# A change to a kernel

A Trainium2 kernel in raw Bass. Each change is traced through the code before it is run; then its result is given, and at the end why.

## The inputs

From the reference program:

~~~python
D_MODEL = 1024
BATCH = 1
SEQ = 1024
DEPTH = 1
DEC_BATCH = 8
DEC_SEQ = 8
PAST_LEN = 1024
PAGE_SIZE = 128
D_MIX = D_MODEL
HEAD_DIM = 64
H_GLA = (3 * D_MIX) // (8 * HEAD_DIM)
GLA_DK = HEAD_DIM // 2
GLA_DV = HEAD_DIM
GLA_LR = 16
GLA_GATE_NORM = 16.0
GLA_CHUNK = 64
GLA_W = H_GLA * GLA_DV
POOL_WIDTH = D_MIX // 4
POOL_WINDOWS = (2, 4, 8, 16)
POOL_GROUP = POOL_WIDTH // 4
POOL_HIST = 16 - 1
H_FOX = (3 * D_MIX) // (8 * HEAD_DIM)
FOX_W = H_FOX * HEAD_DIM
Q_BLOCK = 128
N_META = 16
EPS = 1e-6
SPLIT_SIZES = (H_GLA * GLA_DK, H_GLA * GLA_DK, GLA_W, GLA_LR, GLA_W,
               POOL_WIDTH, POOL_WIDTH,
               FOX_W, FOX_W, FOX_W, H_FOX, FOX_W)
D_IN = sum(SPLIT_SIZES)
SPLIT_IDX = tuple(sum(SPLIT_SIZES[:i + 1]) for i in range(len(SPLIT_SIZES) - 1))
kernel_name = "hymba_gla_pool_fox_step"
_drawn_inputs = setup_inputs
def setup_inputs(seed: int = 0) -> dict:
    key = jax.random.key(seed)
    ks = jax.random.split(key, 24)
    n_pages = PAST_LEN // PAGE_SIZE
    n_used = DEC_BATCH * n_pages
    n_phys = (n_used * 5) // 4
    nrm = jax.random.normal
    page_table = jax.random.permutation(ks[0], n_phys)[:n_used].reshape(DEC_BATCH, n_pages).astype(jnp.int32)
    fox_bias_base = jnp.linspace(1.0, 4.0, H_FOX)[None, :]
    return {
        "x_prompt": nrm(ks[1], (BATCH, SEQ, D_MODEL), jnp.float32),
        "x_sample": nrm(ks[2], (DEC_BATCH, DEC_SEQ, D_MODEL), jnp.float32),
        "cache_fox_k": nrm(ks[3], (DEPTH, n_phys, PAGE_SIZE, H_FOX, HEAD_DIM), jnp.float32),
        "cache_fox_v": nrm(ks[4], (DEPTH, n_phys, PAGE_SIZE, H_FOX, HEAD_DIM), jnp.float32),
        "cache_fox_logf": jax.nn.log_sigmoid(2.0 + 0.5 * nrm(ks[5], (DEPTH, n_phys, PAGE_SIZE, H_FOX), jnp.float32)),
        "state_gla": 0.5 * nrm(ks[6], (DEPTH, DEC_BATCH, H_GLA, GLA_DK, GLA_DV), jnp.float32),
        "state_pool": nrm(ks[7], (DEPTH, DEC_BATCH, POOL_HIST, POOL_WIDTH), jnp.float32),
        "page_table": page_table,
        "meta_tokens": nrm(ks[8], (N_META, D_MODEL), jnp.float32),
        "norm_pre": 1.0 + 0.05 * nrm(ks[9], (DEPTH, D_MODEL), jnp.float32),
        "norm_post": 1.0 + 0.05 * nrm(ks[10], (DEPTH, D_MODEL), jnp.float32),
        "w_in": nrm(ks[11], (DEPTH, D_MODEL, D_IN), jnp.float32) * D_MODEL ** -0.5,
        "gla_w_up": nrm(ks[12], (DEPTH, GLA_LR, H_GLA * GLA_DK), jnp.float32) * GLA_LR ** -0.5,
        "gla_b_gate": 0.1 * nrm(ks[13], (DEPTH, H_GLA * GLA_DK), jnp.float32),
        "gla_norm": 1.0 + 0.05 * nrm(ks[14], (DEPTH, GLA_DV), jnp.float32),
        "pool_w": nrm(ks[15], (DEPTH, 4, POOL_GROUP, POOL_GROUP), jnp.float32) * POOL_GROUP ** -0.5,
        "pool_scale": 1.0 + 0.1 * nrm(ks[16], (DEPTH, POOL_WIDTH), jnp.float32),
        "fox_b_f": fox_bias_base + 0.3 * nrm(ks[17], (DEPTH, H_FOX), jnp.float32),
        "w_out": nrm(ks[18], (DEPTH, D_MIX, D_MODEL), jnp.float32) * D_MIX ** -0.5,
    }
def setup_inputs(seed=0):
    import zlib
    import numpy as np
    out = dict(_drawn_inputs(seed))
    spreads = {}
    factors = {'cache_fox_logf': 3.956}
    for name, (base, spread) in spreads.items():
        noise = np.random.default_rng([zlib.crc32(name.encode()), seed]).standard_normal(out[name].shape)
        drawn = base * np.exp(spread * noise) if base else spread * noise
        out[name] = __import__('jax').numpy.asarray(drawn.astype(out[name].dtype))
    for name, factor in factors.items():
        out[name] = (out[name] * factor).astype(out[name].dtype)
    return out
~~~

## The kernel

This version passes the check below. Parts that the changes do not touch are left out, as marked.

~~~python
from contextlib import ExitStack
import concourse.bass as bass
from concourse import mybir
F32 = mybir.dt.float32
F32R = mybir.dt.float32r
BF16 = mybir.dt.bfloat16
I32 = mybir.dt.int32
ALU = mybir.AluOpType
ACT = mybir.ActivationFunctionType
AX = mybir.AxisListType
P = 128
D = 1024
KT = D // P
SEQ, NMETA = 1024, 16
NB, TS = 8, 8
LP = NMETA + SEQ
NS = NB * TS
NT = LP + NS
TH = NT // 3
NTILE = SEQ // P
# ... lines 21 to 23 left out
PAGE, NPAGE = 128, 8
PAST = PAGE * NPAGE
HIST = 15
CH = 64
# ... lines 28 to 46 left out
C_FK, C_FV, C_GG, C_PG, C_FG = 9, 14, 17, 20, 22
# ... lines 48 to 50 left out
GBLOCKS = [(NMETA + P * j, P) for j in range(NTILE)] + [(LP, NS), (0, NMETA)]
PIECES = [(NMETA, SLOT), (NMETA + SLOT, SLOT), (NMETA + 2 * SLOT, NT - NMETA - 2 * SLOT)]
def side_jobs():
# ... lines 54 to 61 left out
    for j in range(NTILE):
        if j:
            gla += [("out", j - 1)]
        gla += [("scores", j), ("state", 2 * j + 1), ("state", 2 * j + 2)]
    gla += [("sample_scores",), ("out", 7), ("sample_out",), ("sample_state", 0), ("sample_state", 1)]
    for c in range(4):
        s[9 + c] = gla[len(gla) * c // 4:len(gla) * (c + 1) // 4]
    s[13] = [("meansq", i, q) for i in range(3) for q in range(3)]
    s[14] = [("k_rows", t) for t in range(9)]
    s[16] = [("fv_rows", t) for t in range(9)]
    return s
STEPS = {1: (1, 10), 4: (2, 24), 5: (17, 24), 6: (14, 24), 8: (12, 24), 13: (8, 20), 14: (12, 24), 16: (6, 24)}
SIDE = side_jobs()
def p1_chunks(j):
    m = NMETA + P * (j + 1)
    n = -(-m // 512)
    edges = [(m * i // n + 15) // 16 * 16 for i in range(n)] + [m]
    return list(zip(edges[:-1], edges[1:]))
HALF = 512
P1_UNITS = [(j, c) for j in range(NTILE) for c in range(len(p1_chunks(j)))]
P2_UNITS = [(half, b) for half in range(2) for b in range(5 if half == 0 else 9)]
SAMPLE_THIRDS = [(0, 344), (344, 688), (688, 1024)]
def p2_shape(half, b):
    lo = NMETA + HALF * half
# ... lines 86 to 104 stand in the diff
        c0, c1 = p1_chunks(j)[c]
        return (c1 - c0) / 600 + 0.1
    for j, c in P1_UNITS:
        steps.append(([("S", ("P1", 0, j, c))], p1_cost(j, c), 0.0))
# ... lines 109 to 151 stand in the diff
        behind_samples += given == len(samples)
        if behind_samples > WO_BEHIND and k < KT:
            order.append(("W", k))
            if k:
                order.append(("X", k - 1))
            k += 1
        elif k == KT and n == len(steps) - 5:
            order.append(("X", KT - 1))
            order.append(("Y", ("proj", PROJ[0])))
        elif n == len(steps) - 2:
            order.append(("Y", ("proj", PROJ[1])))
    assert given == len(samples) and k == KT
    order.append(("V", behind))
    for n, t in enumerate(PROJ):
        if n >= 2:
            order.append(("Y", ("proj", t)))
        if n:
            order.append(("E", ("proj", PROJ[n - 1])))
        order.append(("S", ("proj", t)))
        if n == 0:
            order.append(("R", ("sum", 2, 1)))
    return order + [("E", ("proj", PROJ[-1]))]
# ... lines 174 to 176 left out
RING = [k for c in range(NCHUNK) for k in SIDE[c]] + [k for t, k in PLAN if t == "R"]
RI = {k: i for i, k in enumerate(RING)}
NSIDE = sum(len(SIDE[c]) for c in range(NCHUNK))
SUSERS = [k for t, k in PLAN if t == "S"]
SF = {k: i for i, k in enumerate(SUSERS)}
def slot_of(user):
    return SF[user] % 2
P1S = [k for k in SUSERS if k[0] == "P1"]
P2S = [k[1:] for k in SUSERS if k[0] == "P2"]
P2I = {k: i for i, k in enumerate(P2S)}
FULL2 = [k for k in P2S if k[2] > 0]
def adds_upto(p, half, b):
    return sum(k[2] > 0 for k in P2S[:P2I[p, half, b] + 1])
def build(nc, a, o):
    with ExitStack() as ctx:
        def sb(name, shape, dt=F32):
            return ctx.enter_context(nc.sbuf_tensor(name, shape, dt))
        def sem(name):
            return ctx.enter_context(nc.semaphore(name))
        YF = sb("YF", [P, 14 * NT])
        Y = YF[:, 0:8 * NT].rearrange("p (s t) -> p s t", t=NT)
        QK = YF[:, 8 * NT:14 * NT].rearrange("p (s t) -> p s t", t=NT)
        xrows = YF[:, 0:9 * D].rearrange("p (t n) -> p t n", n=D)
        VR = sb("VR", [P, 10, 384])
        ident = sb("ident", [P, P])
        identb = sb("identb", [P, P], BF16)
        causal = sb("causal", [P, CH])
        causal_s = sb("causal_s", [NS, NS])
        same_seq = sb("same_seq", [NS, NB])
        page_before = sb("page_before", [NS, NS])
        mask_T = sb("mask_T", [P, P], BF16)
        sel = sb("sel", [P, P], BF16)
        ones_k = sb("ones_k", [P, HD])
        nf_col = sb("nf_col", [P, 9, H])
        pmax = sb("pmax", [P, NTILE, 2, 3])
        nm, nm_r = sb("nm", [P, NTILE, 2]), sb("nm_r", [P, NTILE, 2])
        smax = sb("smax", [96, 2, 3])
        mask_neg = sb("mask_neg", [P, P], BF16)
        pick_q = sb("pick_q", [TS, 96], BF16)
        mask_new = sb("mask_new", [TS, TS], BF16)
        block_mean = sb("block_mean", [P, P])
        pool_w = sb("pool_w", [P, 2, P])
        small = sb("small", [P, 44])
        gpre = small[:, 0:8]
        bgate = small[:, 8:10]
        gnorm = small[:, 10:11]
        pscale = small[:, 11:13]
        eps = small[:, 13:14]
        one = small[:, 14:15]
        ssq = small[:, 15:24]
        nmax = small[:, 24:30]
        rsum = small[:, 30:34]
        rinv = small[:, 34:38]
        zstat = small[:, 38:40]
        zvar = small[:, 24:25]
        head_of = small[:, 40:44]
        ebend = sb("ebend", [P, 2, 25])
        gstate = sb("gstate", [P, 3, 2, DV])
        logf_t = sb("logf_t", [P, 9, H])
        f_sum = sb("f_sum", [H, NS])
        f_last = sb("f_last", [H, NB])
        q_odd = sb("q_odd", [P, H * P])
        ptab = sb("ptab", [1, NB * NPAGE], I32)
        pidx = sb("pidx", [NB * NPAGE, 1], I32)
        PS = ctx.enter_context(nc.psum_tensor("PS", [P, 8, 512], F32))
# ... lines 242 to 248 left out
        _, kpage, pagesB, kT, sprob, q_diag, sprobT0, junk, n3, PT, acc, m3, rec = stage(
# ... lines 250 to 254 left out
        wol_a, _, yh0, yl0, yh1, yl1, xres, zout, woh, wol_b, gpost = stage(
# ... lines 256 to 260 left out
        _, wuh, wul, _, low_h, low_l = stage(
            ("pad_c", [P, 2 * NT], F32), ("wuh", [P, GW], F32R), ("wul", [P, GW], F32R),
            ("pad_d", [P, 2 * NT - 2 * GW], F32), ("low_h", [P, NT], F32R), ("low_l", [P, NT], F32R))
        wo_raw_a, _, wo_raw_b = stage(("wo_raw_a", [P, 6, D], F32), ("pad_b", [P, 6 * NT + 8 * D], F32),
# ... lines 265 to 289 left out
        gstate_s = QK[:, 5, 0:2 * H * DV].rearrange("p (j h v) -> p j h v", j=2, h=H)
        es = QK[:, 5, 2 * H * DV:2 * H * DV + 2 * H]
        es_all = QK[:, 5, 2 * H * DV + 2 * H:2 * H * DV + 2 * H + NB * H].rearrange("p (a i) -> p a i", i=4)
        q_seq = VR[:, 9, :].rearrange("p (h t) -> p h t", h=H)
        k_out = RA[:, 0:9 * 384].rearrange("p (t n) -> p t n", n=384)
        gtmp = [E[:, 4, :], E[:, 5, :]]
        gate_parts = [(E[:, 0, :], E[:, 2, :]), (E[0:64 + H, 1, :], E[0:64 + H, 3, :])]
        squares = RA[:, 3 * D:4 * D]
        rstd, refine = RA[:, 4 * D:4 * D + 9], RA[:, 4 * D + 9:4 * D + 18]
        sprobT = [sprobT0[:, :, :], RA[:, 5 * NT:5 * NT + 9 * 96].rearrange("p (g q) -> p g q", q=96)]
        v_new = q_odd[0:TS, :].rearrange("p (a n) -> p a n", a=2)
        s_rows = VR[0:96, 9, 0:P]
        nf_d = nc.dram_tensor("minus_F", [NB, H, PAST + TS], F32, kind="Internal").ap()
        nfp_d = nc.dram_tensor("minus_Fp", [H, LP], F32, kind="Internal").ap()
        d_x = [sem(f"d_x{t}") for t in range(9)]
        d_gpre, d_const, d_poolw = sem("d_gpre"), sem("d_const"), sem("d_poolw")
        d_w = [sem("d_w0"), sem("d_w1")]
        d_hist, d_idx, d_lf, d_ptab = sem("d_hist"), sem("d_idx"), sem("d_lf"), sem("d_ptab")
        d_nf, d_fl, d_s0 = sem("d_nf"), sem("d_fl"), sem("d_s0")
        d_out = sem("d_out")
        d_pool_out, d_state_out, d_k_out = sem("d_pool_out"), sem("d_state_out"), sem("d_k_out")
        d_k, d_v = [sem(f"d_k{g}") for g in range(NPAGE)], [sem("d_v0"), sem("d_v1")]
        d_nfs, d_nfp, d_nfq = sem("d_nfs"), sem("d_nfp"), sem("d_nfq")
        d_bias = [sem("d_bias0"), sem("d_bias1")]
        d_wo = [sem(f"d_wo{k}") for k in range(KT)]
        d_post, d_xres, d_y = sem("d_post"), sem("d_xres"), sem("d_y")
        consts_set, pool_step = sem("consts_set"), sem("pool_step")
        wz = sem("wz")
        sq_done, rms_done, xs_done = sem("sq_done"), sem("rms_done"), sem("xs_done")
        xt_full, xhi_done, xlo_done = sem("xt_full"), sem("xhi_done"), sem("xlo_done")
        wg_done, whi_done, wlo_done = sem("wg_done"), sem("whi_done"), sem("wlo_done")
        low_high = sem("low_high")
        wup_zero, d_wup, wup_sel, wup_high, wup_low = (
            sem("wup_zero"), sem("d_wup"), sem("wup_sel"), sem("wup_high"), sem("wup_low"))
        in_full = sem("in_full")
        in_free = [sem("in_free0"), sem("in_free1")]
        ring_full = sem("ring_full")
        ring_free = [sem("ring_free0"), sem("ring_free1")]
        ring3_free = [sem(f"ring3_free{i}") for i in range(3)]
        s_full = sem("s_full")
        s_free = [sem("s_free0"), sem("s_free1")]
        act_step, dve_step = sem("act_step"), sem("dve_step")
        abs_done, ln_done, b_done, e_done, kd_sub, kd_exp = (
            sem("abs_done"), sem("ln_done"), sem("b_done"), sem("e_done"), sem("kd_sub"), sem("kd_exp"))
        negF_done, lf_full, lf_low = sem("negF_done"), sem("lf_full"), sem("lf_low")
        p1_done, pmax_low, n3_zero, n3_done = sem("p1_done"), sem("pmax_low"), sem("n3_zero"), sem("n3_done")
        exp_done, pv_done, acc_even = sem("exp_done"), sem("pv_done"), sem("acc_even")
        acc_odd = sem("acc_odd")
        o_free, rec_done, y_fin = sem("o_free"), sem("rec_done"), sem("y_fin")
        page_scanned, fnew_done = sem("page_scanned"), sem("fnew_done")
        kb_moved = sem("kb_moved")
        qheads_done = sem("qheads_done")
        pool_done, kdseq_done, s0_scaled = sem("pool_done"), sem("kdseq_done"), sem("s0_scaled")
# ... lines 343 to 359 left out
        def ring_take(pe, key):
            n, free, before = place(key)
            if before:
                pe.wait_ge(free, before)
# ... lines 364 to 371 left out
        def drained(eng, key):
            _, free, before = place(key)
            eng.wait_ge(free, before + 1)
# ... lines 375 to 385 left out
        def s_head(user, i):
            return PS[:, 2 * slot_of(user) + i, :]
        def s_taken(pe, user):
            if SF[user] < 2:
                return
            last = SUSERS[SF[user] - 2]
            if last[0] == "P1":
                pe.wait_ge(p1_done, P1S.index(last) + 1)
            elif last[0] == "P2":
                pe.wait_ge(exp_done, 2 * P2I[last[1:]] + 2)
            else:
                s_emptied(pe, last)
# ... lines 398 to 401 left out
        def head_rows(h):
            return slice(DK * (h % 4), DK * (h % 4) + DK)
        def group_rows(h):
            return slice(0, P) if h < 4 else slice(0, 64)
# ... lines 406 to 416 left out
        def acc_add(eng, unit, i, done):
            p, half, b = unit
            q0, n, w = p2_shape(half, b)
            lo = NMETA + HALF * half
            at = q0 - lo
            eng.wait_ge(exp_done, 2 * P2I[unit] + i + 1)
            eng.wait_ge(pv_done, P2I[p, half, 0] + 1)
            before = adds_upto(*unit) - 1
            if before:
                eng.wait_ge(done, before)
            mine = acc[0:w, half, i, at:at + n]
            eng.tensor_tensor(mine, mine, pt_buffer(unit)[0:w, i, 0:n], ALU.add).then_inc(done, 1)
# ... lines 429 to 432 left out
        def x_halves(i):
            t = XORDER[i]
            for half in range(2):
                ks = slice(4 * half, 4 * half + 4)
                src = PS[:, (6, 1)[i % 2] + half, :].rearrange("p (k t) -> p k t", t=P)
                yield 2 * i + half + 1, [(src[:, :, r0:r1], (slice(0, P), ks, slice(col, col + r1 - r0)))
# ... lines 439 to 452 left out
        for c in range(NCHUNK):
            W_COUNT.append((W_COUNT[c - 2] if c >= 2 else 0) + 16 * len(CHUNKS[c]))
        @block.sync
        def _(sp):
# ... lines 457 to 553 left out
            def store_rows(which, src, t, done):
                dp, ds = (o["fox_" + which + x].rearrange("z b t h d -> (z b t) (h d)") for x in "ps")
                if t < NTILE:
                    sp.dma_start(dp[P * t:P * t + P], src[:, t, :]).then_inc(done, 16)
                else:
                    sp.dma_start(dp[P * t:LP], src[0:NMETA, t, :]).then_inc(done, 16)
                    sp.dma_start(ds, src[NMETA:NMETA + NS, t, :]).then_inc(done, 16)
# ... lines 561 to 571 left out
            for b in range(NB):
                u = b % 2
                for g in range(NPAGE):
                    if b:
                        sp.wait_ge(ring_full, RI[("page_kT", b - 1, g // 4, 2)] + 1)
# ... lines 577 to 581 left out
                if b >= 2:
                    sp.wait_ge(ring_full, RI[("s_probsT", b - 2, 1)] + 1)
# ... lines 584 to 588 left out
            drained(sp, ("s_attend", NB - 1))
# ... lines 590 to 593 left out
            drained(sp, ("rows", 2))
            sp.dma_start(gpost[:, :], a["norm_post"][0:1, :].to_broadcast([P, D])).then_inc(d_post, 16)
            for n, t in enumerate(PROJ):
                m = P if t < NTILE else NS
                rows = slice(P * t, P * t + P)
                x, y = ((a["x_prompt"][0, rows], o["y_p"][0, rows]) if t < NTILE else
# ... lines 600 to 603 left out
                for half in range(2):
                    cols = slice(D // 2 * half, D // 2 * half + D // 2)
# ... lines 606 to 613 left out
        def _(pool):
            g = pool
            n = [0]
            def link(ins):
                n[0] += 1
                ins.then_inc(pool_step, 1)
                g.wait_ge(pool_step, n[0])
# ... lines 621 to 623 left out
            def keep(ap, pattern, base, mult, fill=0.0, op=ALU.is_ge, last=False):
                ins = g.affine_select(out=ap, in_=ap, compare_op=op, fill=fill, base=base, pattern=pattern,
                                      channel_multiplier=mult)
                if last:
                    ins.then_inc(consts_set, 1)
# ... lines 629 to 633 left out
            for m in (ident, identb):
                link(g.memset(m[:, :], 0.0))
                keep(m[:, :], [[-1, P]], 0, 1, 1.0, ALU.not_equal, last=m is identb)
# ... lines 637 to 641 left out
            for i in range(4):
                r = slice(64 * (i % 2), 64 * (i % 2) + 64)
# ... lines 644 to 650 left out
            g.memset(ones_row, 1.0).then_inc(consts_set, 1)
# ... lines 652 to 660 left out
            keep(causal[0:CH, :], [[1, CH]], 0, -1, last=True)
# ... lines 662 to 669 left out
            for r in (slice(0, 64), slice(64, P)):
# ... lines 671 to 676 left out
            link(g.memset(mask_T[:, :], 0.0))
            keep(mask_T[:, :], [[1, P]], 0, -1, NEG)
            link(g.memset(mask_neg[:, :], 0.0))
            keep(mask_neg[:, :], [[-1, P]], 0, 1, NEG)
# ... lines 681 to 684 left out
            keep(pq, [[0, 3], [0, 2], [1, TS]], 0, -1, 1.0, ALU.not_equal, last=True)
# ... lines 686 to 691 left out
            def load_values(b, i):
                u = b % 2
                if b >= 2 and i == 0:
                    drained(g, ("s_attend", b - 2))
# ... lines 696 to 710 left out
            for kind, key in PLAN:
                if kind == "L":
                    load_values(*key)
                elif kind == "N" and key < 2:
                    g.wait_ge(p1_done, (key + 1) * len(P1_UNITS))
# ... lines 716 to 724 left out
        def _(act):
# ... lines 726 to 751 left out
            def lf_high(t):
                cols = slice(TH * t, TH * t + TH)
# ... lines 754 to 789 left out
            def drain(key):
                kind = key[0]
                if kind == "gate":
                    _, g, t = key
# ... lines 794 to 819 left out
                elif kind == "pool":
                    _, i, q = key
# ... lines 822 to 848 left out
                elif kind == "meansq":
                    _, i, q = key
# ... lines 851 to 861 left out
            def store(c):
                src = chunk_psum(c)
                done = in_free[c % 2]
# ... lines 865 to 867 left out
                elif C_PV <= c < C_PV + 2:
# ... lines 869 to 873 left out
                    act.activation(thirds(pv), src, ACT.Copy).then_inc(done, 1)
# ... lines 875 to 877 left out
                elif C_FK <= c < C_FK + 3:
                    act.wait_ge(in_full, c + 1)
                    act.activation(thirds(QK[:, c - C_FK, :]), src, ACT.Copy).then_inc(done, 1)
                elif c in C_FQ:
# ... lines 882 to 884 left out
                    act.activation(thirds(QK[:, 3 + C_FQ.index(c), :]), src, ACT.Copy, scale=HD ** -0.5).then_inc(done, 1)
# ... lines 886 to 891 left out
                elif C_FV <= c < C_FV + 3:
# ... lines 893 to 896 left out
                    act.activation(thirds(Y[:, 5 + c - C_FV, :]), src, ACT.Copy).then_inc(done, 1)
# ... lines 898 to 940 left out
            def softmax_exp(user):
                if user[0] == "P2":
                    unit = user[1:]
                    p, half, b = unit
                    _, n_, w = p2_shape(half, b)
                    s_ready(act, user)
                    if b == 0:
                        if p:
                            act.wait_ge(ring_full, RI[("sum", p - 1, half)] + 1)
# ... lines 950 to 953 left out
                    for i in range(2):
                        act.activation(pt_buffer(unit)[0:w, i, 0:n_], s_head(user, i)[0:w, 0:n_], ACT.Exp,
# ... lines 956 to 967 left out
            def wo_high(k):
                if k == 0:
                    drained(act, ("s_attend", NB - 1))
                act.wait_ge(d_wo[k], 16)
                act.activation(woh[:, k, :], wo_raw[k], ACT.Copy).then_inc(wohi_done, 1)
            def y_high(n_):
# ... lines 974 to 977 left out
                else:
                    drained(act, ("s_outT", NB - 1))
# ... lines 980 to 982 left out
            for kind, key in PLAN:
# ... lines 984 to 989 left out
                elif kind == "S" and key[0] == "P2":
                    softmax_exp(key)
                elif kind != "R":
                    continue
                elif key[0] == "page_kT":
                    _, b, i, p = key
                    src = ring_ready(act, key)
                    act.activation(kT[:, b % 2, p, 512 * i:512 * i + 512], src, ACT.Copy).then_inc(freed(key), 1)
                elif key[0] == "s_scores" and key[2] == 2:
# ... lines 999 to 1002 left out
                elif key[0] == "s_probsT":
                    _, b, part = key
                    u = b % 2
                    src = ring_ready(act, key)
                    if part:
                        act.activation(sprobT[u][0:TS, NPAGE, :], src[0:TS, 384:480], ACT.Copy)
                    act.activation(sprobT[u][:, 4 * part:4 * part + 4, :],
                                   src[:, 0:384].rearrange("p (g q) -> p g q", g=4), ACT.Copy).then_inc(freed(key), 1)
                elif key[0] == "rows":
# ... lines 1012 to 1015 left out
        def _(dve):
# ... lines 1017 to 1046 left out
            def lf_rest(t):
                cols = slice(TH * t, TH * t + TH)
# ... lines 1049 to 1076 left out
            dve.wait_ge(consts_set, 1)
# ... lines 1078 to 1082 left out
            def split_heads(j):
                c0, m = GBLOCKS[j]
                if j >= 2:
                    dve.wait_ge(ring_full, RI[("out", j - 2)] + 1)
                for g, r, n_ in ((0, P, 4), (1, 64, 2)):
                    ins = dve.tensor_tensor(q_heads[j % 2][0:r, 4 * g:4 * g + n_, 0:m],
                                            E[0:r, g, c0:c0 + m][:, None, :].to_broadcast([r, n_, m]),
                                            head_of[0:r, 0:n_, None].to_broadcast([r, n_, m]), ALU.mult)
                ins.then_inc(qheads_done, 1)
            def drain(key):
# ... lines 1093 to 1120 left out
                elif kind == "scores":
                    j = key[1]
                    src = ring_ready(dve, key)
                    for i in range(2):
                        r = slice(CH * i, CH * i + CH)
# ... lines 1126 to 1140 left out
                elif kind == "sample_q":
# ... lines 1142 to 1145 left out
                    for j in range(2):
                        cols = slice(32 * j, 32 * j + 32)
# ... lines 1148 to 1154 left out
                elif kind == "sample_state":
# ... lines 1156 to 1161 left out
                    part = gstate_s[:, j]
                    dve.tensor_tensor(part, part, src[:, 0:H * DV].rearrange("p (h v) -> p h v", h=H),
                                      ALU.add).then_inc(freed(key), 1)
            def store(c):
                src = chunk_psum(c)
                done = in_free[c % 2]
                if c == C_LF:
                    lf_rest(2)
                elif C_GV <= c < C_GV + 3:
                    dve.wait_ge(in_full, c + 1)
                    dve.tensor_copy(thirds(Y[:, c - C_GV, :]), src).then_inc(done, 1)
                elif c == C_GKA:
# ... lines 1174 to 1176 left out
                    dve.tensor_tensor(thirds(E[:, 4, :]), thirds(E[:, 4, :]), src, ALU.mult).then_inc(done, 1)
                elif c == C_GQA:
                    dve.wait_ge(in_full, c + 1)
                    dve.scalar_tensor_tensor(out=thirds(E[:, 0, :]), in0=src, scalar=DK ** -0.5,
                                             in1=thirds(E[:, 0, :]), op0=ALU.mult, op1=ALU.mult).then_inc(done, 1)
                elif c == C_QKB:
# ... lines 1183 to 1187 left out
                    dve.scalar_tensor_tensor(out=thirds(E[0:64, 1, :]), in0=src[0:64], scalar=DK ** -0.5,
                                             in1=thirds(E[0:64, 1, :]), op0=ALU.mult, op1=ALU.mult).then_inc(done, 1)
# ... lines 1190 to 1199 left out
                elif c in GATES:
                    g = gtmp[GATES.index(c) % 2]
                    dve.wait_ge(gexp_done, GATES.index(c) + 1)
                    if c < C_FG:
# ... lines 1204 to 1207 left out
                        for t in range(3):
                            c0, c1 = max(TH * t, NMETA), TH * t + TH
                            yt = Y[:, c - C_GG, c0:c1]
                            ins = dve.tensor_tensor(yt, yt, src[:, t, c0 - TH * t:], ALU.mult)
# ... lines 1212 to 1216 left out
                    ins.then_inc(done, 1)
# ... lines 1218 to 1221 left out
            def pool_windows(i):
# ... lines 1223 to 1229 left out
                for v, pa, pb_, lead, n_ in ((pv, psA, psB, 1, LP), (hx[i], hA, hB, 2, HX)):
                    cut = (lambda x, r, s0, s1, ld=lead: x[r, s0:s1] if ld == 1 else x[r, :, s0:s1])
                    views.append((v, pa, pb_, n_, cut))
# ... lines 1233 to 1238 left out
                every, low, high = slice(0, P), slice(0, 64), slice(64, P)
                add("a", "v", every, 1)
                if i == 0:
                    add("b", "a", high, 2)
                    ends = ((low, "a", 2), (high, "b", 4))
                else:
# ... lines 1245 to 1247 left out
                    ends = ((low, "a", 8), (high, "b", 16))
                for r, which, w in ends:
# ... lines 1250 to 1257 left out
            def extra(c):
# ... lines 1259 to 1262 left out
                if c == 2:
# ... lines 1264 to 1267 left out
                    dve.wait_ge(consts_set, 2)
# ... lines 1269 to 1277 left out
                                           ).then_inc(b_done, 1)
                    link(dve.tensor_tensor_scan(fcum[:, 0:LP], ones_row[0:H, :], logf[:, 0:LP], 0.0, ALU.mult, ALU.add))
                if c == 3:
                    dve.wait_ge(e_done, 2)
                    for g, r in ((0, P), (1, 64)):
                        for s, e_, c0, c1, w in ((0, NMETA, 0, 1, NMETA), (NMETA, LP, 1, 17, CH), (LP, NT, 17, 25, TS)):
                            b = E[0:r, 4 + g, s:e_].rearrange("p (c t) -> p c t", t=w)
                            ins = dve.tensor_tensor(b, ebend[0:r, g, c0:c1, None].to_broadcast([r, c1 - c0, w]), b,
                                                    ALU.subtract)
                    ins.then_inc(kd_sub, 1)
                    dve.wait_ge(d_lf, 16)
                    for h in range(H):
                        dve.tensor_tensor_scan(page_F[:, h, :], ones_row[:, 0:PAGE], page_lf[:, :, h], 0.0,
                                               ALU.mult, ALU.add).then_inc(page_scanned, 1)
                if c == 4:
                    dve.wait_ge(consts_set, 3)
                    dve.tensor_scalar(ftmp[:, 0:LP], fcum[:, 0:LP], -1.0, None, ALU.mult).then_inc(negF_done, 1)
                if c == C_PV:
                    dve.wait_ge(consts_set, 4)
                if c in (C_PV, C_PV + 1):
                    pool_windows(c - C_PV)
                if c == C_PV + 1:
                    dve.wait_ge(d_fl, 16)
                    fs = f_sum[:, :].rearrange("h (b t) -> h b t", t=TS)
                    dve.tensor_tensor(fs, f_last[:, :, None].to_broadcast([H, NB, TS]), fs, ALU.subtract
                                      ).then_inc(fnew_done, 1)
                if c == 13:
                    dve.wait_ge(orstd_done, 3)
                    for i in range(3):
                        y = Y[:, i, NMETA:NT]
                        dve.scalar_tensor_tensor(out=y, in0=y, scalar=gnorm[:, 0:1], in1=E[:, 3 + i, NMETA:NT],
                                                 op0=ALU.mult, op1=ALU.mult).then_inc(o_normed, 1)
                    dve.wait_ge(o_normed, 3)
            for c in range(1, NCHUNK + 1):
                w_scale(c + 2)
                store(c - 1)
                for key in SIDE[c - 1]:
                    drain(key)
                extra(c - 1)
            dve.wait_ge(gated, len(GATES))
            def sample_queries():
                dve.wait_ge(qdiag_zero, 1)
                chunk_stored(dve, C_FQ[2])
                for p_ in range(3):
                    for i in range(2):
                        r = slice(64 * i, 64 * i + 64)
                        ins = dve.tensor_copy(q_diag[r, p_, :, TS * i:TS * i + TS],
                                              QK[r, 3 + p_, LP:NT].rearrange("p (b t) -> p b t", t=TS))
                ins.then_inc(qdiag_done, 1)
            def row_max(user):
                _, p, j, c = user
                c0, c1 = p1_chunks(j)[c]
# ... lines 1330 to 1336 left out
                for i in range(2):
                    ins = dve.tensor_tensor_reduce(junk[:, n_ % 2, i, 0:c1 - c0], s_head(user, i)[:, 0:c1 - c0], nf_row[i][:, c0:c1],
                                                   1.0, -3e38, ALU.add, ALU.max, pmax[:, j, i, c:c + 1])
                ins.then_inc(p1_done, 1)
            def split_max(p):
                dve.wait_ge(n3_zero, 1)
                dve.wait_ge(p1_done, (p + 1) * len(P1_UNITS))
                if p:
                    drained(dve, ("rows", p - 1))
# ... lines 1346 to 1355 left out
            def finish(user):
# ... lines 1357 to 1364 left out
                for n_half, cols in enumerate((slice(0, D // 2), slice(D // 2, D))):
# ... lines 1366 to 1376 left out
            for kind, key in PLAN:
                if kind == "E":
                    finish(key)
                elif kind == "S" and key[0] == "P1":
                    row_max(key)
                elif kind == "N":
# ... lines 1383 to 1394 left out
                if kind != "R":
                    continue
                if key[0] == "sum":
                    _, p, half = key
# ... lines 1399 to 1404 left out
                elif key == ("page_kT", 0, 0, 0):
                    sample_queries()
                elif key[0] == "s_scores":
                    _, b, i = key
                    u = b % 2
                    c0, c1 = SAMPLE_THIRDS[i]
                    if i == 2:
                        c1 += TS
# ... lines 1413 to 1415 left out
                    dve.tensor_tensor_reduce(sprob[:, u, c0:c1], src[0:96, 0:c1 - c0], sprob[:, u, c0:c1], 1.0, -3e38,
                                             ALU.add, ALU.max, smax[:, u, i:i + 1]).then_inc(freed(key), 1)
                    if i == 2:
                        for k in range(3):
                            drained(dve, ("s_scores", b, k))
                        dve.tensor_reduce(nmax[0:96, u:u + 1], smax[:, u, :], AX.X, ALU.max, negate=True
                                          ).then_inc(smax_done, 1)
                elif key[0] == "s_attend":
# ... lines 1424 to 1430 left out
                elif key[0] == "s_outT":
                    src = ring_ready(dve, key)
                    c0 = LP + TS * key[1]
                    for i in range(2):
                        r = slice(64 * i, 64 * i + 64)
                        y = Y[r, 5:8, c0:c0 + TS]
# ... lines 1437 to 1440 left out
        def _(pe):
            pe.wait_ge(consts_set, 1)
# ... lines 1443 to 1462 left out
            def low_rank(t):
                cols = slice(TH * t, TH * t + TH)
                for k in range(KT):
                    both = (PS[0:64, 0, 0:TH], wh[:, 0, k, 0:64], xh[:, k, cols])
                    rest = (PS[0:32, 0, 0:TH], wh[:, 0, k, 0:32], xl[:, k, cols])
                    if k:
                        pe.matmul(*rest, start=False, stop=False)
                    ins = pe.matmul(*both, start=(k == 0), stop=(k == KT - 1))
                    if k == 0:
                        pe.matmul(*rest, start=False, stop=False)
                ins.then_inc(in_full if t == 2 else lf_full, 1)
            def first_chunks():
                rows_at = {(0, 3): 6, (0, 7): 7}
                for t in range(3):
# ... lines 1477 to 1488 left out
                    cols = slice(TH * t, TH * t + TH)
# ... lines 1490 to 1498 left out
            def project_in(c):
# ... lines 1500 to 1503 left out
                first, last = STEPS.get(c - 1, (3, 3 * KT))
                given = 0
                for t in range(3):
                    cols = slice(TH * t, TH * t + TH)
                    m = chunk_width(c)
                    out = PS[0:m, 3 * (c % 2) + t, 0:TH]
                    for k in range(KT):
# ... lines 1511 to 1517 left out
                        upto = len(jobs) * (min(max(step, first), last) - first) // (last - first)
                        for key in jobs[given:upto]:
                            side(key)
                        given = upto
            def side(key):
                kind = key[0]
                out = ring_take(pe, key)
                if kind == "gate":
                    _, g, t = key
# ... lines 1527 to 1530 left out
                    cols = slice(TH * t, TH * t + TH)
# ... lines 1532 to 1538 left out
                elif kind == "page_prefix":
                    pe.wait_ge(page_scanned, H)
                    pe.wait_ge(consts_set, 3)
# ... lines 1542 to 1547 left out
                elif kind == "v_rows":
                    b = key[1]
                    col, m = GBLOCKS[b]
                    if b == 0:
                        pe.wait_ge(consts_set, 4)
# ... lines 1553 to 1566 left out
                elif kind == "pool":
                    _, i, q = key
# ... lines 1569 to 1583 left out
                elif kind == "state":
# ... lines 1585 to 1591 left out
                    rows = slice(r0, r0 + m)
                    kd = kd_meta if c == 0 else kd_rows[rows, b, :]
                    for h in range(H):
                        ins = pe.matmul(out[head_rows(h), DV * (h // 4):DV * (h // 4) + DV],
                                        kd[:, DK * h:DK * h + DK], VR[rows, b, DV * h:DV * h + DV],
                                        start=True, stop=True)
                elif kind == "scores":
                    j = key[1]
                    pe.wait_ge(qheads_done, j + 1)
                    for h in range(H):
                        r = group_rows(h)
                        for i in range(2):
                            c0 = NMETA + P * j + CH * i
                            ins = pe.matmul(out[CH * i:CH * i + CH, CH * h:CH * h + CH], E[r, 2 + h // 4, c0:c0 + CH],
                                            q_heads[j % 2][r, h, CH * i:CH * i + CH], start=True, stop=True)
                elif kind == "out":
                    j = key[1]
                    drained(pe, ("scores", j))
# ... lines 1610 to 1655 left out
                elif kind == "meansq":
                    _, i, q = key
# ... lines 1658 to 1660 left out
                elif kind in ("k_rows", "fv_rows"):
                    t = key[1]
                    src = QK if kind == "k_rows" else Y[:, 5:8, :]
                    last = C_FK if kind == "k_rows" else C_FV
                    if t == 0:
                        chunk_stored(pe, last + 1)
                        chunk_stored(pe, last + 2)
# ... lines 1668 to 1676 left out
            def page_kT(key):
                _, b, i, p = key
# ... lines 1679 to 1684 left out
            def sample_scores(key):
                _, b, i = key
                c0, c1 = SAMPLE_THIRDS[i]
                for n_ in range(c0 // 512, (c1 - 1) // 512 + 1):
                    for p_ in range(3):
                        drained(pe, ("page_kT", b, n_, p_))
                out = ring_take(pe, key)
                pe.wait_ge(qdiag_done, 1)
                for p_ in range(3):
                    ins = pe.matmul(out[32 * p_:32 * p_ + 32, 0:c1 - c0], q_diag[:, p_, b, :],
                                    kT[:, b % 2, p_, c0:c1], start=True, stop=True)
                if i == 2:
                    at = slice(c1 - c0, c1 - c0 + TS)
# ... lines 1698 to 1702 left out
            def sample_probsT(key):
                _, b, part = key
# ... lines 1705 to 1707 left out
                for g in range(4):
                    c0 = PAGE * (4 * part + g)
                    ins = pe.transpose(out[:, 96 * g:96 * g + 96], sprob[:, u, c0:c0 + PAGE], ident[0:96, 0:96])
                if part:
                    ins = pe.transpose(out[0:TS, 384:480], sprob[:, u, PAST:PAST + TS], ident[0:96, 0:96])
                ins.then_inc(ring_full, 1)
            def sample_attend(key):
                b = key[1]
                u = b % 2
                drained(pe, ("s_probsT", b, 0))
                drained(pe, ("s_probsT", b, 1))
                out = ring_take(pe, key)
                pe.wait_ge(d_v[u], 16 * (NPAGE + 1) * (b // 2 + 1))
                for g in range(NPAGE + 1):
                    for p_ in range(3):
                        cols, qs = slice(P * p_, P * p_ + P), slice(32 * p_, 32 * p_ + 32)
                        v = v_pages[u][:, g, cols] if g < NPAGE else v_new[:, u, cols]
                        pt = sprobT[u][:, g, qs] if g < NPAGE else sprobT[u][0:TS, g, qs]
                        ins = pe.matmul(out[32 * p_:32 * p_ + 32, 0:P], pt, v, start=(g == 0), stop=(g == NPAGE))
                ins.then_inc(ring_full, 1)
            def sample_outT(key):
                drained(pe, ("s_attend", key[1]))
                out = ring_take(pe, key)
                pe.transpose(out[:, 0:96], s_rows, ident[0:96, 0:96]).then_inc(ring_full, 1)
            chunk_stored(pe, NCHUNK - 2)
            def top_scores(user):
                _, p, j, c = user
                c0, c1 = p1_chunks(j)[c]
                q0 = NMETA + P * j
                d0 = max(c0, q0)
                s_taken(pe, user)
                if SF[user] == 1:
                    chunk_stored(pe, NCHUNK - 1)
                for i in range(2):
                    rows = slice(64 * i, 64 * i + 64)
# ... lines 1743 to 1751 stand in the diff
                q0, n_, w = p2_shape(half, b)
                d1 = min(P * b + P, q0 + n_) - q0
                s_taken(pe, user)
                drained(pe, ("rows", p))
                for i in range(2):
                    rows = slice(64 * i, 64 * i + 64)
                    pe.matmul(s_head(user, i)[0:w, 0:n_], QK[rows, p, P * b:P * b + w], QK[rows, 3 + p, q0:q0 + n_],
                              start=True, stop=False)
                for i in range(2):
                    rows = slice(64 * i, 64 * i + 64)
# ... lines 1762 to 1770 stand in the diff
                q0, n_, w = p2_shape(half, b)
                at = q0 - NMETA - HALF * half
                last = 4 if half == 0 else 8
                if b == 0 and (p or half):
                    pe.wait_ge(o_free, 2 * p + half)
                for i in range(2):
                    pe.wait_ge(exp_done, 2 * P2I[unit] + i + 1)
                    h = 2 * p + i
                    ins = pe.matmul(PS[64 * i:64 * i + 64, 4, at:at + n_], VR[0:w, b, HD * h:HD * h + HD],
                                    pt_buffer(unit)[0:w, i, 0:n_], start=(b == 0), stop=(b == last))
                ins.then_inc(pv_done, 1)
            def prob_sums(key):
                _, p, half = key
                out = ring_take(pe, key)
                n_ = adds_upto(p, half, 4 if half == 0 else 8)
                pe.wait_ge(acc_even, n_)
                pe.wait_ge(acc_odd, n_)
                for i in range(2):
                    ins = pe.matmul(out[64 * i:64 * i + 64, :], ones_k[:, :], acc[:, half, i, :], start=True, stop=True)
                ins.then_inc(ring_full, 1)
            def max_rows(key):
                out = ring_take(pe, key).bitcast(BF16)
                pe.wait_ge(n3_done, key[1] + 1)
                for j in range(NTILE):
                    ins = pe.transpose(out[:, P * j:P * j + P], n3[:, j, :], identb[:, :])
                ins.then_inc(ring_full, 1)
            def project_out(user):
# ... lines 1798 to 1805 left out
                for half in range(2):
                    cols = slice(512 * half, 512 * half + 512)
# ... lines 1808 to 1812 left out
            for kind, key in PLAN:
                if kind == "V":
                    attend(key)
                elif kind == "S" and key[0] == "P1":
                    top_scores(key)
                elif kind == "S" and key[0] == "P2":
                    key_scores(key)
                elif kind == "S":
                    project_out(key)
                elif kind != "R":
                    continue
                elif key[0] == "page_kT":
                    page_kT(key)
                elif key[0] == "s_scores":
                    sample_scores(key)
                elif key[0] == "s_probsT":
                    sample_probsT(key)
                elif key[0] == "s_attend":
                    sample_attend(key)
                elif key[0] == "s_outT":
                    sample_outT(key)
                elif key[0] == "sum":
                    prob_sums(key)
                elif key[0] == "rows":
# ... lines 1837 to 1844 left out
def kernel(**inputs):
# ... lines 1846 to 1858 left out
    return tuple(r.results[0][f"out_{name}_dram"] for name, _ in OUTPUTS)
~~~

## The check

Each version is built for the chip and then run in the instruction-level simulator with its race detector on. The run must end, and the outputs must be finite and agree with the reference within bounds. A version can fail by a data race, a semaphore race, a deadlock, NaN or inf, wrong values, a read of memory that it has not written, or a refusal by the build. The simulator fills memory that was never written with NaN and refuses most reads of bytes that still belong to an earlier tile.

## Change 1, to the kernel above

~~~diff
--- before.py
+++ after.py
@@ -86,19 +86,23 @@
     hi = lo + HALF
     q0 = max(lo, P * b)
     return q0, hi - q0, min(P, hi - P * b)
-def sample_steps():
-    steps = []
+def sample_bunches():
+    bunches = []
     for b in range(NB):
-        keys = [("R", ("page_kT", b, i, p), 0.4) for i in range(2) for p in range(3)]
-        scores = [("R", ("s_scores", b, i), 0.65) for i in range(3)]
-        before = [("R", ("s_probsT", b - 1, 0), 0.5), ("R", ("s_probsT", b - 1, 1), 0.6),
-                  ("R", ("s_attend", b - 1), 2.0), ("R", ("s_outT", b - 1), 0.2)] if b else []
+        keys = [("R", ("page_kT", b, i, p), 0.45) for i in range(2) for p in range(3)]
+        scores = [("R", ("s_scores", b, i), 0.6) for i in range(3)]
+        turns = [("R", ("s_probsT", b - 1, 0), 0.45), ("R", ("s_probsT", b - 1, 1), 0.55)] if b else []
+        attend = [("R", ("s_attend", b - 1), 2.0)] if b else []
         loads = [("L", (b + 1, i), 0.0) for i in range(3)] if 1 <= b < NB - 1 else []
-        steps += keys[:2] + before[:1] + keys[2:4] + before[1:2] + keys[4:] + before[2:3]
-        steps += loads[:1] + scores[:1] + loads[1:2] + scores[1:2] + loads[2:] + scores[2:] + before[3:]
+        back = [("R", ("s_outT", b - 2), 0.2)] if b > 1 else []
+        bunches.append(back + keys[:2] + turns[:1])
+        bunches.append(keys[2:4] + turns[1:])
+        bunches.append(keys[4:])
+        bunches.append(attend + loads[:1] + scores[:1])
+        bunches.append(loads[1:] + scores[1:])
     last = NB - 1
-    return steps + [("R", ("s_probsT", last, 0), 0.5), ("R", ("s_probsT", last, 1), 0.6),
-                    ("R", ("s_attend", last), 2.0), ("R", ("s_outT", last), 0.2)]
+    bunches.append([("R", ("s_outT", last - 1), 0.2), ("R", ("s_probsT", last, 0), 0.5), ("R", ("s_probsT", last, 1), 0.6)])
+    return bunches + [[("R", ("s_attend", last), 2.0)], [("R", ("s_outT", last), 0.2)]]
 def plan():
     steps = []
     def p1_cost(j, c):
@@ -109,43 +113,50 @@
     steps.append(([("N", 0)], 0.0, 3.0))
     steps.append(([("R", ("rows", 0))], 0.0, 1.5))
     soon, later = [], []
-    behind = None
+    behind, rest = None, []
     for p in range(3):
         ahead = list(P1_UNITS) if p < 2 else []
         for n, (half, b) in enumerate(P2_UNITS):
             now, soon, later = soon, later, []
+            sums = [item for item in now if item[0] == "R" and item[1][0] == "sum"]
+            now = rest + [item for item in now if item not in sums]
+            rest = []
             cost = p2_shape(half, b)[1] / 240 + 0.2
             now.append(("S", ("P2", p, half, b)))
+            upto = len(P1_UNITS) - round(len(P1_UNITS) * max(0, 1 - (n + 1) / 10))
+            while ahead and len(P1_UNITS) - len(ahead) < upto:
+                j, c = ahead.pop(0)
+                if now[-1][1][0] == "P2":
+                    now.append(("S", ("P1", p + 1, j, c)))
+                else:
+                    rest.append(("S", ("P1", p + 1, j, c)))
+                cost += p1_cost(j, c)
+                if not ahead:
+                    soon.append(("N", p + 1))
+                    later.append(("R", ("rows", p + 1)))
             if behind:
                 now.append(("V", behind))
                 if behind[2] == (4 if behind[1] == 0 else 8):
                     later.append(("R", ("sum", behind[0], behind[1])))
+            now += sums
             behind = (p, half, b)
-            upto = len(P1_UNITS) - round(len(P1_UNITS) * max(0, 1 - (n + 1) / 10))
-            while ahead and len(P1_UNITS) - len(ahead) < upto:
-                j, c = ahead.pop(0)
-                now.append(("S", ("P1", p + 1, j, c)))
-                cost += p1_cost(j, c)
-                if not ahead:
-                    soon.append(("N", p + 1))
-                    later.append(("R", ("rows", p + 1)))
             steps.append((now, cost, 0.0))
     assert not soon and not later
-    samples = sample_steps()
+    samples = sample_bunches()
     ends = len(P1_UNITS) + 2 + 2 * len(P2_UNITS) - SAMPLES_EARLY
     whole = sum(c for _, c, _ in steps[:ends])
-    given, spent, all_samples = 0, 0.0, sum(c for _, _, c in samples)
+    given, spent, all_samples = 0, 0.0, sum(c for some in samples for _, _, c in some)
     order, done, k, behind_samples = [], 0.0, 0, 0
     for n, (items, cost, least) in enumerate(steps):
         order += items
         done += cost
         here = 0.0
         while n >= 2 and given < len(samples) and (
-                here < least or n + 1 >= ends or spent + samples[given][2] / 2 < all_samples * done / whole):
-            kind, key, c = samples[given]
-            order.append((kind, key))
-            spent += c
-            here += c
+                here < least or n + 1 >= ends or spent + sum(c for _, _, c in samples[given]) / 2 < all_samples * done / whole):
+            for kind, key, c in samples[given]:
+                order.append((kind, key))
+                spent += c
+                here += c
             given += 1
             if n + 1 >= ends and len(samples) - given < 4:
                 break
@@ -1743,9 +1754,11 @@
                     ins = pe.matmul(s_head(user, i)[:, 0:c1 - c0], QK[rows, 3 + p, q0:q0 + P], QK[rows, p, c0:c1],
                                     start=True, stop=(d0 >= c1))
                 if d0 < c1:
-                    for i in range(2):
-                        ins = pe.matmul(s_head(user, i)[:, d0 - c0:c1 - c0], identb[:, :], mask_neg[:, d0 - q0:c1 - q0],
-                                        start=False, stop=True)
+                    for part in range(2):
+                        for i in range(2):
+                            rows = slice(64 * (i ^ part), 64 * (i ^ part) + 64)
+                            ins = pe.matmul(s_head(user, i)[:, d0 - c0:c1 - c0], identb[rows, :],
+                                            mask_neg[rows, d0 - q0:c1 - q0], start=False, stop=(part == 1))
                 ins.then_inc(s_full, 1)
             def key_scores(user):
                 _, p, half, b = user
@@ -1762,9 +1775,11 @@
                     ins = pe.matmul(s_head(user, i)[0:w, 0:n_], sel[rows, 0:w], m3[rows, p % 2, q0 - NMETA:q0 - NMETA + n_],
                                     start=False, stop=(d1 <= 0))
                 if d1 > 0:
-                    for i in range(2):
-                        ins = pe.matmul(s_head(user, i)[0:w, 0:d1], identb[:, 0:w], mask_T[:, q0 - P * b:q0 - P * b + d1],
-                                        start=False, stop=True)
+                    for part in range(2):
+                        for i in range(2):
+                            rows = slice(64 * (i ^ part), 64 * (i ^ part) + 64)
+                            ins = pe.matmul(s_head(user, i)[0:w, 0:d1], identb[rows, 0:w],
+                                            mask_T[rows, q0 - P * b:q0 - P * b + d1], start=False, stop=(part == 1))
                 ins.then_inc(s_full, 1)
             def attend(unit):
                 p, half, b = unit
~~~

### Trace

1. The diff, hunk by hunk.
- Hunk 1: `sample_steps` becomes `sample_bunches`. Ring keys and `"L"` loads are grouped, `s_outT` moves from b-1 to b-2, and `s_attend` now leads a bunch. It touches ring order `RI`, `s_rows`, `kT`, `sprob`, `sprobT` and `d_v`.
- Hunk 2: in `plan`, a P1 unit moves between `S P2` and `V behind`. Extra P1 units are deferred through `rest`, and `sum` items move behind `V`. It touches `SF`, `slot_of` (banks 0 to 3), `p1_done`, `exp_done`, `o_free` and `acc`.
- Hunk 2, end: samples are handed out a bunch at a time.
- Hunk 3: `top_scores` splits the mask matmul into four K=64 matmuls on banks `2*slot+i`, then `s_full`.
- Hunk 4: the same split in `key_scores`, with `mask_T`.

2. Sample order per sequence b, old and new.
Old: kT×2, probsT(b-1,0), kT×2, probsT(b-1,1), kT×2, attend(b-1), scores×3 with loads, outT(b-1).
New: outT(b-2), kT×2, probsT(b-1,0), kT×2, probsT(b-1,1), kT×2, attend(b-1), L0, scores0, L1, L2, scores1, scores2.
outT(b-2) at the head of b directly follows scores2 of b-1, which is where the old list put it. The tail is outT(6), probsT(7,0), probsT(7,1), attend(7), outT(7) in both versions. The ring-key sequence among samples is therefore identical; only L2 moves ahead of scores1.
Can the single `s_rows` buffer be overwritten early? outT(b-2) still precedes attend(b-1), as before. The `"L"` items run on Pool behind `drained(g, ("s_attend", b - 2))`. For L(b+1,0) that is attend(b-1), which is earlier in the plan.

3. P1 hand-out. `p1_chunks` has m = 144, 272, 400 (1 chunk each), 528 to 912 (2 chunks, j=3..6) and 1040 (3 chunks). That gives 14 units.
`upto = 14 - round(14*(1-(n+1)/10))` for n=0..9:
- 12.6→13, upto 1
- 11.2→11, upto 3
- 9.8→10, upto 4
- 8.4→8, upto 6
- 7, upto 7
- 5.6→6, upto 8
- 4.2→4, upto 10
- 2.8→3, upto 11
- 1.4→1, upto 13
- 0, upto 14

Two units come at n=1, 3, 6 and 8. There the first follows P2 (`now[-1][1][0] == "P2"`) and the second goes to `rest`.

4. Does `N` come before a deferred P1 unit? The 14th unit pops alone at n=9 and goes into `now`. Step 9 is therefore rest unit 13, P2, unit 14, V. `N` is at n=10 and `rows` at n=11, so `split_max`'s wait `p1_done >= (p+1)*14` follows all 14 `row_max` calls in DVE order. `rest` is empty after n=9, and the P1 order is unchanged.

5. `SUSERS` order. For old step n=1 followed by n=2 it was P2(1), P1a, P1b, P2(2). The new order is P2(1), P1a, then P1b from `rest`, then P2(2). The sequence is the same, so `SF`, the slots and the `s_taken` targets are unchanged.
Can PE now block? The new PE order is S P2(n), S P1a, V(n-1). P1a waits on user SF-2.
- If that user is a P1, it needs `p1_done`, which comes from a DVE `row_max` earlier in the plan.
- If it is P2(n-1), it needs `exp_done >= 2*P2I+2`, which `attend(n-1)` also needs.

Any ACT wait for exp(n-1) on earlier PE work, such as `pv_done` for buffer reuse, can only name V(n-2) or earlier without blocking `attend(n-1)` itself. V(n-2) was issued in step n-1. The lines (950 to 953, 1383 to 1394) are left out.

6. Moved sums. V(p,0,4) is issued at n=5. `later` is appended after the swap at the top of the step, so it becomes `soon` at n=6 and `now` at n=7. sum(p,0) now follows V(p,1,1) in step 7, where before it led the step.
`attend` for (p,1,0) sits at n=6 and waits on `o_free >= 2*p + 1`. That wait precedes sum(p,0) in both versions, so `o_free` cannot come from the sum's drain, or the passing code would hang. V(p,1,1) has no such wait because b≠0.

7. The ACT wait `ring_full >= RI[("sum", p-1, half)] + 1` at b=0.
- half 0: sum(p-1,0) lies a whole head pair earlier.
- half 1: V(p-1,1,8) is at n=0 of p, the sum is at the end of n=2, and exp(p,1,0) is at n=5.

PE reaches the sum in step 2 after P2(2), P1 and V(1), none of which needs exp(p,1,0). The final `("sum", 2, 1)` line is unchanged. The `assert not soon and not later` holds: at p=2, n=13 `behind` is (2,1,7), and sum(2,0) left at n=7.

8. Does a later sum read overwritten data? `prob_sums` reads `acc[:, half]` after `acc_even`/`acc_odd >= adds_upto(...)`. Units of the other half write the other `half` index, and step 7's wait guards the same half. The DVE drain of a sum also involves the bank 4 result, which is released by `o_free` before the sum in both versions (step 6). Its saved copy must survive one more `V`; those lines (1399 to 1404) are left out. No new half finishes within that one step: the next last-V after n=7 is at n=0 of the next p.

9. Tail constants. `steps` still has 14+2+42 = 58 entries, and `k == KT` is asserted. There are now 8×5+3 = 43 bunches. `SAMPLES_EARLY` and `WO_BEHIND` are left out. From `n + 1 >= ends` the loop hands out bunches until fewer than 4 remain, then one per step. The old list went through the same rule. The new last three bunches need no more steps, so `given == len(samples)` and the W count keep comparable room. The exact margin cannot be formed.

10. Hunks 3 and 4, values. The sum of `identb[0:64,:]ᵀ·mask[0:64]` and `identb[64:128,:]ᵀ·mask[64:128]` is the full identity product. Each head gets both halves: i=0 takes rows 0 then 64, and i=1 takes rows 64 then 0. Both operands start at the same partition, are bf16 and in SBUF. All have `start=False`, onto columns written by the `start=True` matmul. The arithmetic is unchanged.

11. Hunks 3 and 4, banks. Let A be bank 2s and B bank 2s+1. PE issues:
- scores (rows 0-63)→A
- scores (rows 64-127)→B
- mask (0-63)→A
- mask (64-127)→B
- mask (64-127)→A
- mask (0-63)→B

Bank A now receives a write from row tile 0 and, two instructions later, one from row tile 64, with no semaphore between them. Bank B has the mirror case. The Trainium skill, "PSUM — Partial Sum Buffer", states that different row tiles must not access one bank at the same time, that software must synchronise them, and that such writes raised a collision when measured. The Trainium skill, "TensorE: Matmul & The Clock Gate", states that matmuls start and end in program order, but that tiles in distinct row groups run concurrently, starting a few nanoseconds apart. Program order therefore does not exclude overlap.
Does the matmul in between separate them? mask (64-127)→A shares its row group with the preceding mask (64-127)→B, which can itself overlap mask (0-63)→A. Any separation comes from timing, and no wait provides it. mask (0-63)→B follows the row-64 write to B in the same way. Before the change, the only other writer of each bank was a full-array K=128 matmul. The suspicion stays open.

12. First occurrence. For P1 unit (0,0,0): c0=0, c1=144, q0=16, d0=16 < 144. The split runs in the very first score step, on banks 0 and 1, columns 16:144, all 128 partitions.

13. Weighing. The plan changes keep the user and ring-sample orders, and no cycle was found in steps 4 to 9; unseen lines leave a small risk of a hang or a failed assert. The cross-row-tile writes of step 11 are in every build and are met at the first score unit. The forecast is a PSUM bank conflict between unordered row-tile matmuls.

Verdict before the run: it fails with a data race (chance of passing: 42 in 100).

### Result

The version failed with a data race.

~~~text
PsumBankConflict: PSUM bank conflict (core 0): PE WRITE(PS) and the earlier PE WRITE(PS) both use PSUM bank 0, partitions 0-31, and nothing orders them: the earlier instruction is PE instruction #2475 and engine PE is only synchronized with PE instructions through #2400. PSUM collision: two Tensor Engine matmuls from different row tiles (stationary operands at SBUF partitions 0 and 64, tiling mode 64x128) write the same PSUM bank quadrant (partitions 0-127 and 0-127) without ordering. The PE array runs different row tiles of one tiling mode concurrently; on trn2 this is NRT error 1004 (PSUM_COLLISION) at 4 or more fp32 columns per matmul and silently wrong sums at 1-2 columns.
Prior Instruction I-7451 :  PE Matmult out=[dt.float32@PS_set+16:[[4096, 128], [1, 128]]] in=[dt.bfloat16@mask_neg_set:[[128, 64], [1, 128]], dt.bfloat16@identb_set:[[128, 64], [1, 128]]] start_tensor_calc=False stop_tensor_calc=False tile_size=(64, 128) tile_position=(0, 0) 
Current Instruction I-7453 :  PE Matmult out=[dt.float32@PS_set+16:[[4096, 128], [1, 128]]] in=[dt.bfloat16@mask_neg_set+8192:[[128, 64], [1, 128]], dt.bfloat16@identb_set+8192:[[128, 64], [1, 128]]] start_tensor_calc=False stop_tensor_calc=True tile_size=(64, 128) tile_position=(64, 0) 
~~~

## Trying a fix

Step 11 found it, step 12 its place: in bank 0, I-7453 (tile_position (64, 0)) follows I-7451 (PE #2475, tile (0, 0)), while PE is synchronized only through #2400. The repair needs a completion wait between the `part` rounds, in `top_scores` and likewise `key_scores`, keeping the split.

~~~diff
--- before.py
+++ after.py
@@ -350,4 +350,5 @@
         page_scanned, fnew_done = sem("page_scanned"), sem("fnew_done")
         kb_moved = sem("kb_moved")
+        mask_half = sem("mask_half")
         qheads_done = sem("qheads_done")
         pool_done, kdseq_done, s0_scaled = sem("pool_done"), sem("kdseq_done"), sem("s0_scaled")
@@ -1742,4 +1743,9 @@
                 pe.transpose(out[:, 0:96], s_rows, ident[0:96, 0:96]).then_inc(ring_full, 1)
             chunk_stored(pe, NCHUNK - 2)
+            mask_turns = [0]
+            def mask_turn(ins):
+                mask_turns[0] += 1
+                ins.then_inc(mask_half, 1)
+                pe.wait_ge(mask_half, mask_turns[0])
             def top_scores(user):
                 _, p, j, c = user
@@ -1756,4 +1762,6 @@
                 if d0 < c1:
                     for part in range(2):
+                        if part:
+                            mask_turn(ins)
                         for i in range(2):
                             rows = slice(64 * (i ^ part), 64 * (i ^ part) + 64)
@@ -1777,4 +1785,6 @@
                 if d1 > 0:
                     for part in range(2):
+                        if part:
+                            mask_turn(ins)
                         for i in range(2):
                             rows = slice(64 * (i ^ part), 64 * (i ^ part) + 64)
~~~

The increment sits on the last matmul of round 0, and matmuls complete in order, so the wait covers both banks, scores included. PE waits only on its own issued work, 24 times in P1 and 30 in P2, so it cannot deadlock there. One more semaphore is needed. The larger risk is the new plan order: the first score unit stopped the run, so a later race, or a hang over left-out waits, may still show. Chance of passing: 77 in 100.

The patched version passed the check.

The run confirms that the waits between the two `part` rounds, in `top_scores` and `key_scores`, order the row tiles, and that the new plan order runs to its end; the patched version was not run on a chip. The patch cures the fault and keeps the split. It gives up overlap between the two rounds of one unit. The conflict in `key_scores` is read from the code, since the failing run stopped in `top_scores`, and its hunk was not tested alone.

## Why change 1 failed

The Trainium skill, "PSUM — Partial Sum Buffer", decides the case: different row tiles must not write one bank at once, and software must synchronise them. Before the change each score bank saw one 64-row tile (`rows = slice(64 * i, 64 * i + 64)`) plus a full 128-row `identb` mask matmul. The fault is real on trn2 where the writes overlap, with an error status at masks this wide (not run on a chip).

The trace in hindsight. The forecast was right. Step 11 decided it, with step 12 placing it at the first score unit.

Step 11's list of writers is that of `top_scores`. In `key_scores` the `sel[rows, 0:w]` matmul also writes each bank, from the same row tile as the scores, so the argument stands.

Step 7 puts sum(p-1,0) a whole head pair before exp(p,0,0). The sum is at n=7 of the 14 steps of p-1, so it lies seven steps before, and the conclusion stands.

Steps 5, 8 and 9 rested on left-out lines. The failing version was built and reached its first score unit, which settles step 9's asserts. The patched version keeps the plan and passed, which settles in the simulator the doubts about a hang and about step 8's saved copy.

To carry over. When matmuls of fewer than 128 rows write one PSUM bank, as the halves of a split matmul do, list the start partition of the stationary operand for every write to that bank. Two different row tiles of one tiling mode that write the same bank and 32-partition quadrant with only program order between them can collide.
